# A change to a kernel

A Trainium2 kernel in Tile. Each change is traced through the code before it is run; then its result is given, and at the end why.

## The inputs

From the reference program:

~~~python
D_MODEL = 1024
BATCH = 1
SEQ = 256
DEPTH = 1
NSA_HEADS = 8
NSA_KV_GROUPS = 2
NSA_HPG = NSA_HEADS // NSA_KV_GROUPS
HEAD_DIM = 64
NSA_WIDTH = NSA_HEADS * HEAD_DIM
KV_WIDTH = NSA_KV_GROUPS * HEAD_DIM
CMP_BLOCK = 32
CMP_STRIDE = 16
CMP_HIDDEN = 128
SEL_BLOCK = 64
N_SEL = 16
WINDOW = 512
Q_BLOCK = 128
NSA_N_BRANCH = 3
ROPE_THETA = 500000.0
ROT_DIM = HEAD_DIM // 4
S5_WIDTH = 512
S5_GROUP_DIM = 16
S5_GROUPS = S5_WIDTH // S5_GROUP_DIM
S5_STATE = 64
N_MEM = 256
MEM_HEADS = 4
MEM_HEAD_DIM = 128
MEM_WIDTH = MEM_HEADS * MEM_HEAD_DIM
N_BRANCH = 3
N_EXPERTS = 32
TOP_K = 4
D_FF = 1024
SWIGLU_LIMIT = 7.0
SWIGLU_ALPHA = 1.702
MOE_BLOCK = 256
LN_EPS = 1e-5
DEEPNORM_ALPHA = (2 * DEPTH) ** 0.25
DEEPNORM_BETA = (8 * DEPTH) ** -0.25
SPLIT_WIDTHS = (NSA_WIDTH, KV_WIDTH, KV_WIDTH, KV_WIDTH, KV_WIDTH, KV_WIDTH, KV_WIDTH,
                NSA_HEADS * NSA_N_BRANCH, S5_WIDTH, MEM_WIDTH, N_BRANCH * D_MODEL)
IN_WIDTH = sum(SPLIT_WIDTHS)
F32 = jnp.float32
~~~

The reference program's inputs, by name, type and shape:

~~~text
x: float32 [1, 256, 1024]
mem: float32 [1, 256, 1024]
positions: int32 [1, 256]
ln_emb_g: float32 [1024]
ln_emb_b: float32 [1024]
w_in: float32 [1, 1024, 5400]
pe_k_cmp: float32 [1, 32, 64]
pe_v_cmp: float32 [1, 32, 64]
w_kcmp1: float32 [1, 32, 64, 128]
w_kcmp2: float32 [1, 128, 64]
w_vcmp1: float32 [1, 32, 64, 128]
w_vcmp2: float32 [1, 128, 64]
s5_a_re: float32 [1, 32, 64]
s5_a_im: float32 [1, 32, 64]
s5_log_dt: float32 [1, 32]
s5_b_re: float32 [1, 32, 64, 16]
s5_b_im: float32 [1, 32, 64, 16]
s5_c_re: float32 [1, 32, 16, 64]
s5_c_im: float32 [1, 32, 16, 64]
s5_d: float32 [1, 512]
w_s5_glu: float32 [1, 512, 2048]
w_mem_kv: float32 [1, 1024, 1024]
w_nsa_out: float32 [1, 512, 1024]
w_mem_out: float32 [1, 512, 1024]
w_o: float32 [1, 1024, 1024]
ln1_g: float32 [1, 1024]
ln1_b: float32 [1, 1024]
w_router: float32 [1, 1024, 32]
b_router: float32 [1, 32]
w_gate_up: float32 [1, 32, 1024, 2048]
b_gate_up: float32 [1, 32, 2048]
w_down: float32 [1, 32, 1024, 1024]
b_down: float32 [1, 32, 1024]
ln2_g: float32 [1, 1024]
ln2_b: float32 [1, 1024]
~~~

## The kernel

This version passes the check below. Parts that the changes do not touch are left out, as marked.

~~~python
import math
from contextlib import ExitStack
import numpy as np
import concourse.bass as bass
import concourse.tile as tile
from concourse import mybir
from concourse.bass import ds
from concourse.masks import make_identity
from concourse._compat import with_exitstack
F32 = mybir.dt.float32
F32R = mybir.dt.float32r
BF = mybir.dt.bfloat16
I32 = mybir.dt.int32
U32 = mybir.dt.uint32
AF = mybir.ActivationFunctionType
OP = mybir.AluOpType
AX = mybir.AxisListType
D = 1024
T = 256
NT = 2
KT = 8
NE = 32
DFF = 1024
HD = 64
ROT = 16
ROPE_THETA = 500000.0
LN_EPS = 1e-5
ALPHA = 2.0 ** 0.25
LIMIT = 7.0
SWIGLU_ALPHA = 1.702
NEG = -1e30
CLAMP = 1e20
TINY = float(np.finfo(np.float32).tiny)
MAGIC = 1.5 * 2.0 ** 23
TWO_PI = 2.0 * math.pi
C1 = 6.28125
C2 = float(np.float32(TWO_PI - C1))
C3 = float(np.float32(TWO_PI - C1 - float(np.float32(TWO_PI - C1))))
HEADS = [0, 4, 1, 5, 2, 6, 3, 7]
CAP = 64
PSUM = bass.MemoryType.PSUM
NU, NW, NS, NZ = 11, 3, 4, 4
PATTERN = "uuzzsuuuuwuwwuszssu"
ORDER = ("v0 P0 v1 k0 P1 k1 P2 V0 P3 V1 q0 q1 r0 e0 r1 P4 P5 m0 c0 m1 c1 e1 a0 a1 P6 a2 a3 b0 b1 P7 "
         "Y C b2 b3 N0 g0 N1 h0 h1 g1 g2 L1 B g3 N2 h2 s0 s1 h3 L1 L1 N3 s2 s3 o0 o1")
LOAD1, LOAD2, LOAD3 = 1, 1, 0
WOT = "uzsssuzu"
SUBS = "VGGG"
L1B = ["mm", "sc", "mm", "sc"]
BANKS = {"mm": 2, "tr": 2, "sc": 3, "av": 1}
WHERE = {"xT1": "s", "r": "s", "e": "z", "l1s": "s", "bf": "z", "pm": "u", "qms": "u"}
@with_exitstack
def block_kernel(ctx: ExitStack, tc: tile.TileContext, a: dict, out: bass.AP):
    nc = tc.nc
    V, S, G, PE = nc.vector, nc.scalar, nc.gpsimd, nc.tensor
    cp = ctx.enter_context(tc.tile_pool(name="cp", bufs=1))
    slots = ctx.enter_context(tc.tile_pool(name="slots", bufs=1))
    def big(name, shape, dt=F32, tag="u", bufs=NU):
        return slots.tile(shape, dt, tag=tag, name=name, bufs=bufs)
    def at(name):
        t = WHERE.get(name, "u")
        return dict(tag=t, bufs={"u": NU, "w": NW, "s": NS, "z": NZ}[t])
    def chunk(src, n=2048, k=1, tag="w", bufs=NW):
        t = slots.tile([128, 2048], F32, tag=tag, name="w", bufs=bufs)
        o = t[:, :n]
        nc.sync.dma_start(o if k == 1 else o.rearrange("p (k d) -> p k d", k=k), src)
        return t
    def tt(o, x, y, op):
        V.tensor_tensor(o, x, y, op=op)
    def gg(o, x, y, op):
        G.tensor_tensor(o, x, y, op=op)
    ident = cp.tile([128, 128], F32)
    make_identity(nc, ident)
    stack = cp.tile([128, NE], F32)
# ... lines 75 to 77 left out
    slot = cp.tile([128, 128], F32)
    G.iota(slot, pattern=[[0, 2], [1, CAP]], base=0, channel_multiplier=0, allow_small_or_imprecise_dtypes=True)
    posm = cp.tile([128, NT, NE], F32)
    gmat = cp.tile([128, NT, NE], F32)
    nblk = cp.tile([1, NE + 1], I32)
    lc = cp.tile([128, 2, KT], F32)
    hb2 = cp.tile([128, D], BF)
    count = cp.tile([1, NE], F32)
    cf = cp.tile([1, 3, NE], F32)
    late = cp.tile([128, 1], F32)
    def inv_sqrt(st, v, n=1):
        hv = st.tile([128, n], F32, tag="nr_h", name="nr_h")
        y = st.tile([128, n], F32, tag="nr_y", name="nr_y")
        w = st.tile([128, n], F32, tag="nr_w", name="nr_w")
        V.tensor_scalar(w.bitcast(I32), v.bitcast(I32), 1, None, op0=OP.logical_shift_right)
# ... lines 93 to 102 left out
    def normalise(src, dst, st):
        bs = st.tile([128, 2, 6], F32, tag="bs", name="bs")
        for i in range(2):
            V.bn_stats(bs[:, i, :], src[:, i * 512:(i + 1) * 512])
        mv = st.tile([128, 2], F32, tag="mv", name="mv")
        V.bn_aggr(mv, bs.rearrange("p a b -> p (a b)"))
        V.tensor_scalar(mv[:, 1:2], mv[:, 1:2], LN_EPS, None, op0=OP.add)
        rs = inv_sqrt(st, mv[:, 1:2])
        V.tensor_scalar(dst, src, mv[:, 0:1], rs, op0=OP.subtract, op1=OP.mult)
    def vectors(g, b):
        t = cp.tile([16, 128], F32, name="gb" + g.tensor.name)
        for i, s in enumerate((g, b)):
            nc.sync.dma_start(t[8 * i:8 * i + 8], s.rearrange("(r c) -> r c", r=8))
        return t
    def spread(t, i, p):
        for j in range(4):
            PE.matmul(p[:, j * 128:(j + 1) * 128], ident[0:16, 4 * i + j:4 * i + j + 1].to_broadcast([16, 128]), t,
                      start=True, stop=True)
        return p
    def load_gb(g, b):
        t = big("lgb", [128, 2, D])
        for i, s in enumerate((g, b)):
            nc.sync.dma_start(t[:, i, :], bass.AP(tensor=s.tensor, offset=s.offset, ap=[[0, 128], [1, D]]))
        return t
    share = [0]
    def load_chunk(e, c):
        tag = PATTERN[share[0] % len(PATTERN)]
        share[0] += 1
        if c < KT:
            src, k = a["w_gate_up"][e, c * 128:(c + 1) * 128, :], 1
        else:
            r = c - KT
            src, k = a["w_down"][e, r * 256:(r + 1) * 256, :].rearrange("(p i) d -> p (i d)", i=2), 1
        return chunk(src, k=k, tag=tag, bufs={"u": NU, "w": NW, "s": NS, "z": NZ}[tag])
    early = []
    def load_some(n):
        for _ in range(n):
            early.append(load_chunk(len(early) // 12, len(early) % 12))
    with ExitStack() as fx:
        fp = fx.enter_context(tc.tile_pool(name="fp", bufs=1, side="right"))
        f2 = fx.enter_context(tc.tile_pool(name="f2", bufs=2, side="right"))
        ps = fx.enter_context(tc.tile_pool(name="ps", bufs=1, space=PSUM))
        def bank(tag="mm", bufs=None):
            return ps.tile([128, 512], F32, tag=tag, name=tag, bufs=BANKS[tag])
        def split(dst, src, eng=None):
            hi, lo = dst
            S.activation(hi, src, AF.Copy)
            (eng or V).tensor_tensor(lo, src, hi.bitcast(F32), op=OP.subtract)
        def split_half(t, i, n=2048, tag="s", bufs=NS):
            m = n // 2
            hl = slots.tile([128, 2, 1024], F32R, tag=tag, name="hl", bufs=bufs)
            parts = [hl[:, j, :m] for j in range(2)]
            split(parts, t[:, i * m:(i + 1) * m])
            return parts
        def mm3(o, lhsT, rhs, start, stop):
            PE.matmul(o, lhsT(0), rhs(0), start=start, stop=False)
            PE.matmul(o, lhsT(0), rhs(1), start=False, stop=False)
            PE.matmul(o, lhsT(1), rhs(0), start=False, stop=stop)
        def load_rows(name):
            t = big(name, [128, NT, D])
            for i in range(NT):
                nc.sync.dma_start(t[:, i, :], a[name][i * 128:(i + 1) * 128, :])
            return t
        def small(name, shape, dt=F32):
            t = fp.tile(shape, dt, tag="s_" + name, name="s_" + name)
            nc.sync.dma_start(t, a[name])
            return t
        def transpose_rows(src, dst, t, n=KT, scale=None, tag="tr", eng=None):
            for k0 in range(0, n, 4):
                m = min(4, n - k0)
# ... lines 173 to 175 left out
                p3 = p[:, :m * 128].rearrange("p (k c) -> p k c", k=m)
                sl = lambda x: x[:, k0:k0 + m, t * 128:(t + 1) * 128]
                if isinstance(dst, list):
                    split([sl(x) for x in dst], p3)
                elif eng:
                    eng.tensor_copy(sl(dst), p3)
                else:
                    S.activation(sl(dst), p3, AF.Copy, scale=1.0 if scale is None else scale)
        def feature_major(src, xT, emit):
            def step(c):
                w = src(c, 2048)
                p = bank()
                w4 = w.rearrange("p (m k c) -> p m k c", m=2, k=KT)
                for m in range(2):
                    for k in range(KT):
                        PE.matmul(p[:, m * T:(m + 1) * T], w4[:, m, k, :], xT[:, k, :],
                                  start=k == 0, stop=k == KT - 1)
                emit(slice(2 * c, 2 * c + 2), p.rearrange("p (m t) -> p m t", m=2))
            return step
        def token_major(src, xT, n, emit):
            ps_ = []
            def step(c):
                if c == 0:
                    ps_.extend(bank() for _ in range(NT))
                w = src(c, 4 * n)
                w3 = w[:, :4 * n].rearrange("p (k c) -> p k c", k=4)
                for k in range(4 * c, 4 * c + 4):
                    for t in range(NT):
                        PE.matmul(ps_[t][:, :n], xT[:, k, t * 128:(t + 1) * 128], w3[:, k % 4, :],
                                  start=k == 0, stop=k == KT - 1)
                if c == 1:
                    for t in range(NT):
                        emit(t, ps_[t][:, :n])
            return step
        def dram(name):
            return lambda c, n: chunk(a[name][c], n)
        def copy_to(dst, scale=1.0):
            def emit(m, p):
                S.activation(dst[:, m], p, AF.Copy, scale=scale)
            return emit
        xin = load_rows("x")
        lec = small("ln_emb_gc", [128, 2, KT])
        mem = load_rows("mem")
        memk = [chunk(a["w_memk"][c]) for c in range(2)]
        w_u = [chunk(a["w_u"][0])]
        pos_i = small("positions", [128, NT], I32)
        lr = small("s5_a_re", [128, 16])
        li = small("s5_a_im", [128, 16])
        ldt = small("s5_log_dt", [128, 16])
        bcr = big("bcr", [128, 4, 512])
        c4 = [bcr[:, i, :].rearrange("p (j c) -> p j c", j=16) for i in range(4)]
        nc.sync.dma_start(c4[0], a["s5_c_re"])
        nc.sync.dma_start(c4[1], a["s5_c_im"])
        dsk = small("s5_d", [128, 4])
        w_u.append(chunk(a["w_u"][1], tag="z", bufs=NZ))
        b_in = chunk(a["s5_b"], n=1024, tag="z", bufs=NZ)
        mv = f2.tile([128, NT, 2], F32, tag="mv2", name="mv")
        for t in range(NT):
            bs = f2.tile([128, 2, 6], F32, tag="bs", name="bs")
# ... lines 235 to 237 left out
        var = f2.tile([128, NT], F32, tag="var", name="var")
        V.tensor_scalar(var, mv[:, :, 1], LN_EPS, None, op0=OP.add)
        rs = inv_sqrt(f2, var, NT)
        nmr = f2.tile([128, NT], F32, tag="nmr", name="nmr")
        V.scalar_tensor_tensor(nmr, mv[:, :, 0], -1.0, rs, op0=OP.mult, op1=OP.mult)
        memT = big("memT", [128, KT, T])
        for t in range(NT):
            transpose_rows(mem[:, t, :], memT, t, tag="sc")
        h = big("h", [128, NT, D])
        for i in range(2):
            for t in range(NT):
                o, x = (z[:, t, i * 512:(i + 1) * 512] for z in (h, xin))
                if t == 0:
                    V.tensor_scalar(o, x, mv[:, t, 0:1], rs[:, t:t + 1], op0=OP.subtract, op1=OP.mult)
                else:
                    S.activation(o, x, AF.Identity, scale=rs[:, t:t + 1], bias=nmr[:, t:t + 1])
        kvm = big("kvm", [128, 2048])
        kTm = kvm[:, :1024].rearrange("p (h k) -> p h k", h=4)
        vm = kvm[:, 1024:].rearrange("p (t k) -> p t k", t=NT)
        memk_step = feature_major(lambda c, n: memk[c], memT, copy_to(kTm))
        memk_step(0)
        hT = big("hT", [128, KT, T])
        for k0 in range(0, KT, 2):
# ... lines 261 to 272 left out
        uT = big("uT", [128, 4, T])
# ... lines 274 to 278 left out
        def embed(t):
            if t == 0:
                gb0.append(load_gb(a["ln_emb_g"], a["ln_emb_b"]))
            for i, op in enumerate((OP.mult, OP.add)):
                tt(h[:, t], h[:, t], gb0[0][:, i], op)
        gb0 = []
        tio = fp.tile([128, T], F32)
        G.iota(tio, pattern=[[1, T]], base=0, channel_multiplier=0, allow_small_or_imprecise_dtypes=True)
        def sm(name, n=16):
            return fp.tile([128, n], F32, name="z_" + name)
        def reduce_angle(th, n, name):
            k = sm(name + "k", n)
            V.tensor_scalar(k, th, 1.0 / TWO_PI, MAGIC, op0=OP.mult, op1=OP.add)
            V.tensor_scalar(k, k, MAGIC, None, op0=OP.subtract)
            r = sm(name + "r", n)
            V.scalar_tensor_tensor(r, k, -C1, th, op0=OP.mult, op1=OP.add)
            V.scalar_tensor_tensor(r, k, -C2, r, op0=OP.mult, op1=OP.add)
            V.scalar_tensor_tensor(r, k, -C3, r, op0=OP.mult, op1=OP.add)
            V.tensor_scalar(r, r, math.pi * (1 - 1e-7), -math.pi * (1 - 1e-7), op0=OP.min, op1=OP.max)
            return r
        def sincos(r, n, name):
            s, c = sm(name + "s", n), sm(name + "c", n)
            S.activation(s, r, AF.Sin)
            S.activation(c, r, AF.Sin, scale=0.5)
            tt(c, c, c, OP.mult)
            V.tensor_scalar(c, c, -2.0, 1.0, op0=OP.mult, op1=OP.add)
            return s, c
        step, lrs, mag, th = sm("step"), sm("lrs"), sm("mag"), sm("th")
# ... lines 307 to 315 left out
        V.tensor_scalar(abr, abr, 1.0, None, op0=OP.subtract)
# ... lines 317 to 338 left out
        tt(cim, cim, c4[1], OP.add)
        psi, psh, psl = sm("psi"), sm("psh"), sm("psl")
        V.tensor_scalar(psi, phi, 1.0 / TWO_PI, None, op0=OP.mult)
        V.tensor_scalar(psh, psi, MAGIC / 65536.0, MAGIC / 65536.0, op0=OP.add, op1=OP.subtract)
        V.scalar_tensor_tensor(psl, psh, TWO_PI, phi, op0=OP.mult, op1=OP.subtract)
        V.tensor_scalar(psl, psl, 1.0 / TWO_PI, None, op0=OP.mult)
        bT = b_in[:, :1024].rearrange("p (q i c) -> p q i c", q=4, i=2)
        invf = fp.tile([128, 8], F32)
        for i in range(8):
            G.memset(invf[:, i:i + 1], float(np.float32(ROPE_THETA) ** np.float32(-(2 * i) / ROT)))
        posf = fp.tile([128, NT], F32)
        V.tensor_copy(posf, pos_i)
        ang = fp.tile([128, NT * 8], F32)
# ... lines 352 to 354 left out
        mask = fp.tile([128, 256], F32)
        G.memset(mask, 0.0)
        G.affine_select(out=mask[:, 128:256], in_=mask[:, 128:256], pattern=[[-1, 128]],
                        compare_op=OP.is_ge, fill=NEG, base=0, channel_multiplier=1)
        cmask = fp.tile([128, NT, 16], F32)
# ... lines 360 to 363 left out
        wide = fp.tile([16, 240], F32)
        G.memset(wide, 0.0)
        G.tensor_copy(wide[:, 112:128], ident[0:16, 0:16])
        qk = big("qk", [128, NT, 14, HD])
        mis = big("mis", [128, 2048])
        vtok = mis[:, 0:816].rearrange("p (t k) -> p t k", t=NT)
        cvb = mis[:, 1024:1536].rearrange("p (i c) -> p i c", i=4)
        kT = mis[:, 1536:2048].rearrange("p (b k) -> p b k", b=2)
        qq = big("qq", [128, 2, 4, T])
        qT, qmT = qq[:, 0], qq[:, 1]
        half_pi = fp.tile([128, 1], F32)
        G.memset(half_pi, math.pi / 2)
        ybank = [None]
        def s5_pair(jp):
            q = jp // 2
            z4 = big("z4", [128, 4, 2, T], tag="z", bufs=NZ)
            v4 = big("v4", [128, 4, 2, T], tag="z", bufs=NZ)
            cw, sw, w0, w1 = (z4[:, i] for i in range(4))
            vr, vi, ph, sn = (v4[:, i] for i in range(4))
            for jj in range(2):
                S.activation(ph[:, jj, :], tio, AF.Copy, scale=psh[:, 2 * jp + jj:2 * jp + jj + 1])
            V.tensor_scalar(sn, ph, MAGIC, MAGIC, op0=OP.add, op1=OP.subtract)
            tt(ph, sn, ph, OP.subtract)
            for jj in range(2):
                j = 2 * jp + jj
                V.scalar_tensor_tensor(ph[:, jj, :], tio, psl[:, j:j + 1], ph[:, jj, :], op0=OP.mult, op1=OP.add)
            S.activation(sn, ph, AF.Sin, scale=-math.pi)
            S.activation(ph, ph, AF.Abs)
            S.activation(ph, ph, AF.Sin, scale=-math.pi, bias=half_pi)
            S.activation(cw, sn, AF.Square, scale=math.sqrt(2.0))
            S.activation(cw, cw, AF.Copy, scale=-1.0, bias=1.0)
            V.scalar_tensor_tensor(sw, sn, 2.0, ph, op0=OP.mult, op1=OP.mult)
            bu = [bank("sc", 3) for _ in range(2)]
            for ri in range(2):
                for jj in range(2):
                    r0 = 32 * (2 * (jp % 2) + jj)
                    PE.matmul(bu[jj][:, ri * T:(ri + 1) * T], bT[r0:r0 + 32, q, ri, :], uT[r0:r0 + 32, q, :],
                              start=True, stop=True)
            for jj in range(2):
                tt(vr[:, jj, :], bu[jj][:, :T], cw[:, jj, :], OP.mult)
                tt(w0[:, jj, :], bu[jj][:, T:], sw[:, jj, :], OP.mult)
                tt(vi[:, jj, :], bu[jj][:, T:], cw[:, jj, :], OP.mult)
                tt(w1[:, jj, :], bu[jj][:, :T], sw[:, jj, :], OP.mult)
            tt(vr, vr, w0, OP.add)
            tt(vi, vi, w1, OP.subtract)
            for v_ in (vr, vi):
                for jj in range(2):
                    mb = mag[:, 2 * jp + jj:2 * jp + jj + 1].to_broadcast([128, T])
                    V.tensor_tensor_scan(v_[:, jj, :], mb, v_[:, jj, :], 0.0, op0=OP.mult, op1=OP.add)
            tt(w0, sw, vi, OP.mult)
            tt(w1, sw, vr, OP.mult)
            tt(vr, cw, vr, OP.mult)
            tt(vi, cw, vi, OP.mult)
            tt(vr, vr, w0, OP.subtract)
            tt(vi, vi, w1, OP.add)
            if jp % 2 == 0:
                ybank[0] = bank("av", 1)
            y = ybank[0]
            for m_, v_, st in ((cre, vr, True), (cim, vi, False)):
                for jj in range(2):
                    r0 = 32 * (2 * (jp % 2) + jj)
                    PE.matmul(y[r0:r0 + 32, :T], m_[:, 2 * jp + jj, :], v_[:, jj, :], start=st, stop=not st)
            if jp % 2:
                V.scalar_tensor_tensor(yT[:, q, :], uT[:, q, :], dsk[:, q:q + 1], y[:, :T], op0=OP.mult, op1=OP.add)
        memv_step = token_major(dram("w_memv"), memT, 512, copy_to(vm))
        pek = small("pe_k_cmp", [128, 16])
# ... lines 430 to 432 left out
        def emit_q(t, p):
            S.activation(qk[:, t, 0:8, :], p.rearrange("p (h d) -> p h d", d=HD), AF.Copy)
        def emit_k(t, p):
            S.activation(qk[:, t, 8:14, :], p.rearrange("p (h d) -> p h d", d=HD), AF.Copy)
        k_step = token_major(dram("w_k"), hT, 384, emit_k)
        v_step = token_major(dram("w_v"), hT, 408, copy_to(vtok))
        q_step = token_major(dram("w_q"), hT, 512, emit_q)
        gn = fp.tile([128, NT, 24], F32)
        def rope(t):
            rot = qk[:, t, :, 0:16].rearrange("p h (x i) -> p h x i", x=2)
            cb = rcos[:, None, None, t * 8:(t + 1) * 8].to_broadcast([128, 14, 2, 8])
            sb = rsin[:, None, None, t * 8:(t + 1) * 8].to_broadcast([128, 14, 2, 8])
            ra = f2.tile([128, 14, 2, 8], F32, tag="ra", name="ra", bufs=1)
            rb = f2.tile([128, 14, 2, 8], F32, tag="rb", name="rb", bufs=1)
            tt(ra, rot, cb, OP.mult)
            tt(rb, rot, sb, OP.mult)
            tt(rot[:, :, 0, :], ra[:, :, 0, :], rb[:, :, 1, :], OP.subtract)
            tt(rot[:, :, 1, :], ra[:, :, 1, :], rb[:, :, 0, :], OP.add)
            transpose_rows(qk[:, t, 10:14, :].rearrange("p h d -> p (h d)"), kT, t, 2)
            transpose_rows(qk[:, t, 0:8, :].rearrange("p h d -> p (h d)"), qT, t, 4, scale=HD ** -0.5)
        qm_step = feature_major(dram("w_qm"), hT, copy_to(qmT, 128 ** -0.5))
        pms = []
        def mem_head(hh):
            if hh == 0:
                pms.append(big("pm", [128, 4, NT, T], **at("pm")))
            pm = pms[0][:, hh]
            mx = f2.tile([128, 2], F32, tag="mx", name="mx")
            sums = f2.tile([128, 2], F32, tag="sums", name="sums")
            sc = bank("sc", 3)
            s3 = sc.rearrange("p (t k) -> p t k", t=2)
            for t in range(NT):
                PE.matmul(s3[:, t, :], qmT[:, hh, t * 128:(t + 1) * 128], kTm[:, hh, :], start=True, stop=True)
            V.tensor_reduce(mx, s3, axis=AX.X, op=OP.max, negate=True)
            for t in range(NT):
                S.activation(pm[:, t, :], s3[:, t, :], AF.Exp, bias=mx[:, t:t + 1], accum_out=sums[:, t:t + 1])
            V.reciprocal(sums, sums)
            for t in range(NT):
                V.tensor_scalar(pm[:, t, :], pm[:, t, :], sums[:, t:t + 1], None, op0=OP.mult)
            p = bank("tr")
            for kk in range(2):
                for t in range(NT):
                    n = kk * 2 + t
                    PE.transpose(p[:, n * 128:(n + 1) * 128], pm[:, t, kk * 128:(kk + 1) * 128], ident)
            pt = f2.tile([128, 4, 128], F32, tag="pTm", name="pt", bufs=1)
            S.activation(pt, p.rearrange("p (n c) -> p n c", n=4), AF.Copy)
            av = bank("av", 1)
            for kk in range(2):
                PE.matmul(av[:, :T], vm[:, kk, hh * 128:(hh + 1) * 128],
                          pt[:, 2 * kk:2 * kk + 2, :].rearrange("p n c -> p (n c)"), start=kk == 0, stop=kk == 1)
            S.activation(qmT[:, hh, :], av[:, :T], AF.Copy)
        hidT = fp.tile([128, 2, 2, 16], F32)
        hx = fp.tile([128, 2, 2, 16], F32)
        def compress(wi):
            pe, name = ((pek, "w_kcmp1"), (pev, "w_vcmp1"))[wi]
            p = bank("tr")
            for g in range(2):
                for t in range(NT):
                    src = qk[:, t, 8 + g, :] if wi == 0 else vtok[:, t, g * HD:(g + 1) * HD]
                    for hi in range(2):
                        PE.matmul(p[hi * HD:(hi + 1) * HD, (g * 2 + t) * 128:(g * 2 + t + 1) * 128], src, ident,
                                  start=True, stop=True)
            p4 = p.rearrange("d (g c s) -> d g s c", g=2, s=16)
            xa = fp.tile([128, 16, 2, 16], F32, tag="xa", name="xa")
            G.memset(xa[:, :, :, 15:16], 0.0)
            for g in range(2):
                for hi in range(2):
                    r = slice(hi * HD, (hi + 1) * HD)
                    tt(xa[r, :, g, 0:15], p4[r, g, :, hi:hi + 15],
                       pe[r, :, None].to_broadcast([HD, 16, 15]), OP.add)
            w = chunk(a[name])
            hp = bank("tr")
            for s in range(16):
# ... lines 505 to 507 left out
            hs = fp.tile([128, 128], F32, tag="hs", name="hs")
            S.activation(hs, hp[:, :128], AF.Copy)
            p2 = bank("tr")
            PE.matmul(p2[:, :32], hs, stack, start=True, stop=True)
            S.activation(hidT[:, wi], p2[:, :32].rearrange("p (g c) -> p g c", g=2), AF.Copy)
        ckT = fp.tile([128, 15], F32)
        cv = fp.tile([16, 128], F32)
# ... lines 515 to 532 left out
        pcT = fp.tile([128, NT, 128], F32)
        def cmp_scores(t):
            pc = fp.tile([128, 8, 16], F32, tag="pc", name="pc")
            V.memset(pc, 0.0)
            sc = [bank("sc", 3) for _ in range(2)]
            for hh in range(8):
                i, g = divmod(hh, 2)
                PE.matmul(sc[g][:, i * 16:i * 16 + 15], qT[g * 64:(g + 1) * 64, i, t * 128:(t + 1) * 128],
                          ckT[g * 64:(g + 1) * 64, :], start=True, stop=True)
            for g in range(2):
                tt(pc.rearrange("p (i g) c -> p g i c", g=2)[:, g, :, 0:15],
                   sc[g][:, :64].rearrange("p (i c) -> p i c", i=4)[:, :, 0:15],
                   cmask[:, None, t, 0:15].to_broadcast([128, 4, 15]), OP.add)
            mx = f2.tile([128, 8], F32, tag="cmx", name="cmx")
            pv = pc[:, :, 0:15]
            V.tensor_reduce(mx, pv, axis=AX.X, op=OP.max)
            V.tensor_scalar(mx, mx, -CLAMP, None, op0=OP.max)
            tt(pv, pv, mx[:, :, None].to_broadcast([128, 8, 15]), OP.subtract)
            S.activation(pv, pv, AF.Exp)
            sm8 = f2.tile([128, 8], F32, tag="csm", name="csm")
            V.tensor_reduce(sm8, pv, axis=AX.X, op=OP.add)
            V.tensor_scalar(sm8, sm8, TINY, None, op0=OP.max)
            V.reciprocal(sm8, sm8)
            tt(sm8, sm8, gn[:, t, :].rearrange("p (h b) -> p h b", b=3)[:, :, 0], OP.mult)
            tt(pv, pv, sm8[:, :, None].to_broadcast([128, 8, 15]), OP.mult)
            p = bank("tr")
            PE.transpose(p[:, :128], pc.rearrange("p h c -> p (h c)"), ident)
            S.activation(pcT[:, t, :], p[:, :128], AF.Copy)
        def nsa_pair(i):
            prs = big("pr", [128, 1536], tag="z", bufs=NZ)
            pr = {}
            for t in range(NT):
                nk = 128 * (t + 1)
                scs = []
                for g in range(2):
                    sc = bank("sc", 3)
                    s3 = sc[:, :2 * nk].rearrange("p (b k) -> p b k", b=2)
                    PE.matmul(s3, qT[g * 64:(g + 1) * 64, i, t * 128:(t + 1) * 128],
                              kT[g * 64:(g + 1) * 64, :, 0:nk], start=True, stop=True)
                    scs.append(s3)
                for g in range(2):
                    hh = 2 * i + g
                    o = 512 * t + g * 2 * nk
                    pr_ = prs[:, o:o + 2 * nk].rearrange("p (b k) -> p b k", b=2)
                    pr[g, t] = pr_
                    mx = f2.tile([128, 2], F32, tag="mx", name="mx")
                    sums = f2.tile([128, 2], F32, tag="sums", name="sums")
                    tt(pr_, scs[g], mask[:, None, 256 - nk:256].to_broadcast([128, 2, nk]), OP.add)
                    V.tensor_reduce(mx, pr_, axis=AX.X, op=OP.max, negate=True)
                    for b in range(2):
                        S.activation(pr_[:, b, :], pr_[:, b, :], AF.Exp, bias=mx[:, b:b + 1],
                                     accum_out=sums[:, b:b + 1])
                    V.tensor_scalar(sums, sums, TINY, None, op0=OP.max)
                    V.reciprocal(sums, sums)
                    tt(sums, sums, gn[:, t, hh * 3 + 1:hh * 3 + 3], OP.mult)
                    for b in range(2):
                        V.tensor_scalar(pr_[:, b, :], pr_[:, b, :], sums[:, b:b + 1], None, op0=OP.mult)
            av = bank("av", 1)
            PE.matmul(av[:, :T], cvb[:, i, :], pcT.rearrange("p t c -> p (t c)"), start=True, stop=False,
                      skip_group_check=True)
            for b in range(2):
                pts = []
                for g in range(2):
                    p = bank("tr")
                    for n, (t, kk) in enumerate(((0, 0), (1, 0), (1, 1))):
                        PE.transpose(p[:, n * 128:(n + 1) * 128], pr[g, t][:, b, kk * 128:(kk + 1) * 128], ident)
                    pt = f2.tile([128, 3, 128], F32, tag="pT", name="pt", bufs=3)
                    S.activation(pt, p[:, :384].rearrange("p (n c) -> p n c", n=3), AF.Copy)
                    pts.append(pt)
                vb = 128 * (1 + b)
                for kk in range(2):
                    for g in range(2):
                        o = av[g * 64:(g + 1) * 64]
                        PE.matmul(o[:, kk * 128:T], vtok[:, kk, vb + g * 64:vb + g * 64 + 64],
                                  pts[g][:, 2 * kk:2 + kk, :], start=False, stop=(b == 1 and kk == 1),
                                  skip_group_check=True)
            S.activation(qT[:, i, :], av[:, :T], AF.Copy)
        def gate_step(b, dst, func=AF.Copy, scale=1.0):
            return feature_major(lambda c, n: chunk(a["w_g"][4 * b + c], n), hT,
                                 lambda m, p: S.activation(dst[:, m], p, func, scale=scale))
        g1_step, g2_step, g0_step = gate_step(1, macc), gate_step(2, th2), gate_step(0, th0, AF.Tanh, 0.5)
        ysTs = []
        def s5_done():
            S.activation(gn, vtok[:, :, 384:408], AF.Tanh, scale=0.5)
            V.tensor_scalar(gn, gn, 0.5, 0.5, op0=OP.mult, op1=OP.add)
            gelu2(nc, yT, yT, ysc)
            ys = big("ys", [128, 2, 4, T], F32R)
            ysTs.extend((ys[:, 0], ys[:, 1]))
            split(ysTs, yT)
            S.activation(macc, macc, AF.Tanh, scale=0.5)
        nc.sync.dma_start(lc, a["ln1_gc"])
        wr = small("w_router", [128, KT, NE])
        brt = small("b_router", [128, NE])
        onesf = fp.tile([128, 128], F32)
        G.memset(onesf, 1.0)
        wb = fp.tile([128, KT, NE], F32, tag="xa", name="wb")
        wbs = fp.tile([128, NE], F32)
        gg(wb, wr, lc[:, 1, :, None].to_broadcast([128, KT, NE]), OP.mult)
        V.tensor_reduce(wbs, wb.rearrange("p k e -> p e k"), axis=AX.X, op=OP.add)
        gg(wr, wr, lc[:, 0, :, None].to_broadcast([128, KT, NE]), OP.mult)
        pb_ = bank("tr")
        PE.matmul(pb_[:, :NE], onesf, wbs, start=True, stop=True)
        tt(brt, brt, pb_[:, :NE], OP.add)
        bias = big("bias", [128, 2 * DFF + 2 * D], BF)
        def prepare_biases():
            for n, o, w in (("b_gate_up", 0, 2 * DFF), ("b_down", 2 * DFF, D)):
                bf = big("bf", [128, w], **at("bf"))
                for i in range(4):
                    nc.sync.dma_start(bf[32 * i:32 * i + 32], a[n])
                b = bias[:, o:o + w]
                S.activation(b, bf, AF.Copy)
                G.memset(b[32:64], 0.0)
                for r in (64, 96):
                    tt(bf[r:128], bf[r:128], b[r:128], OP.subtract)
                    S.activation(b[r:128], bf[r:128], AF.Copy)
        def product(w4, x, p):
            for mi in range(2):
                for k in range(4):
                    mm3(p[:, mi * T:(mi + 1) * T], lambda i: w4[i][:, mi, k, :], lambda i: x[i][:, k, :],
                        k == 0, k == 3)
            return p.rearrange("p (m t) -> p m t", m=2)
        def half(w, i):
            return [x.rearrange("p (m k c) -> p m k c", m=2, k=4) for x in split_half(w, i)]
# ... lines 656 to 671 left out
        def s5_out(c):
            w = chunk(a["w_s5_glu"][c])
            pa, pb = (product(half(w, i), ysTs, bank()) for i in range(2))
            m = slice(2 * c, 2 * c + 2)
            if c % 2 == 0:
                e2.append(big("e2", [128, 4, 2, T], **at("e")))
            e0, e1 = (e2[-1][:, 2 * (c % 2) + i] for i in range(2))
            S.activation(e0, pb, AF.Tanh, scale=0.25)
            V.scalar_tensor_tensor(e1, e0, 1.0, pa, op0=OP.add, op1=OP.mult)
            V.scalar_tensor_tensor(macc[:, m], macc[:, m], 1.0, e1, op0=OP.add, op1=OP.mult)
        def cmp_all():
            compressed()
            for t in range(NT):
                cmp_scores(t)
# ... lines 686 to 698 left out
        def nsa_out(m2):
            if m2 % 2 == 0:
                wn.append(chunk(a["w_nsa_out"][m2 // 2]))
            m = slice(2 * m2, 2 * m2 + 2)
            p = product(half(wn[-1], m2 % 2), qTs, bank())
            if m2 == 0:
                es.append(big("e", [128, 4, 2, T], **at("e")))
            e = es[-1][:, m2]
            V.scalar_tensor_tensor(e, th0[:, m], 1.0, p, op0=OP.add, op1=OP.mult)
            tt(e, e, macc[:, m], OP.add)
            split([z_[:, m, :] for z_ in mgT], e)
        load_some(LOAD1)
        gb1 = vectors(a["ln1_g"], a["ln1_b"])
        eio = fp.tile([128, NE], F32)
        G.iota(eio, pattern=[[1, NE]], base=0, channel_multiplier=0, allow_small_or_imprecise_dtypes=True)
        onesb = fp.tile([128, 128], BF)
        G.tensor_copy(onesb, onesf)
        G.affine_select(out=onesf, in_=onesf, pattern=[[1, 128]], compare_op=OP.is_gt, fill=0.0, base=0,
                        channel_multiplier=-1)
        before = fp.tile([128, 128], BF)
# ... lines 719 to 721 left out
        def project(t, n, k):
            mm3(pz[t][n], lambda j: mgT[j][:, k, t * 128:(t + 1) * 128],
                lambda j: wo[k][j][:, n * 512:(n + 1) * 512], k == 0, k == KT - 1)
        def load_wo(c):
            w = chunk(a["w_o"][c])
            for i in range(2):
                k = len(wo)
                wo.append(split_half(w, i, tag=WOT[k], bufs={"u": NU, "s": NS, "z": NZ}[WOT[k]]))
# ... lines 730 to 761 left out
        selb = fp.tile([128, NT, NE], BF)
        for t in range(NT):
            zt = h[:, t, :]
            hs = [(slice(n * 512, (n + 1) * 512), zt[:, n * 512:(n + 1) * 512]) for n in range(2)]
            bs = f2.tile([128, 2, 6], F32, tag="bs", name="bs")
# ... lines 767 to 769 left out
            mv = f2.tile([128, 2], F32, tag="mv", name="mv")
# ... lines 771 to 781 left out
            lt = f2.tile([128, 128], F32, tag="lt", name="lt")
# ... lines 783 to 785 left out
            lgt = f2.tile([128, NE], F32, tag="lgt", name="lgt")
            tt(lgt, p[:, :NE], brt, OP.add)
            v8 = f2.tile([128, 8], F32, tag="v8", name="v8")
            i8 = f2.tile([128, 8], U32, tag="i8", name="i8")
            f8 = f2.tile([128, 8], F32, tag="f8", name="f8")
# ... lines 791 to 793 left out
            eq = f2.tile([128, 4, NE], F32, tag="eq", name="eq")
            sel = f2.tile([128, NE], F32, tag="sel", name="sel")
# ... lines 796 to 804 left out
            e4 = f2.tile([128, 4], F32, tag="e4", name="e4")
            nm = f2.tile([128, 2], F32, tag="nm", name="nm")
# ... lines 807 to 823 left out
    def residual(x):
        V.tensor_scalar(late, x, ALPHA, ALPHA, op0=OP.min, op1=OP.max)
        for i in range(2):
            for t in range(NT):
                at = acc[:, t, i * 512:(i + 1) * 512]
                V.scalar_tensor_tensor(at, at, late, l1s[:, i], op0=OP.mult, op1=OP.mult)
                V.scalar_tensor_tensor(at, l1s[:, 2 + i], ALPHA, at, op0=OP.mult, op1=OP.add)
    def further_blocks(x):
        for b in range(3):
            V.tensor_scalar(cf[:, b, :], count, float(CAP * (b + 1)), None, op0=OP.is_gt)
        tt(cf[:, 0, :], cf[:, 0, :], cf[:, 1, :], OP.add)
        tt(cf[:, 0, :], cf[:, 0, :], cf[:, 2, :], OP.add)
        V.tensor_reduce(cf[:, 1, 0:1], cf[:, 0, :], axis=AX.X, op=OP.max)
        V.tensor_copy(nblk[:, :NE], cf[:, 0, :])
        V.tensor_copy(nblk[:, NE:], cf[:, 1, 0:1])
    main = ctx.enter_context(ExitStack())
    mp = main.enter_context(tc.tile_pool(name="mp", bufs=2, side="right"))
    pm = main.enter_context(tc.tile_pool(name="pm", bufs=1, space=PSUM))
    def expert(mp, pm, gu, dn, pick_e, pos_e, gate_e, slots, then=None, last=None):
        sel = mp.tile([128, CAP], BF, tag="sel", name="sel")
        G.tensor_copy(sel, pick_e.to_broadcast([128, CAP]))
        oh = mp.tile([128, NT, CAP], BF, tag="oh", name="oh")
        og = mp.tile([128, NT, 128], F32, tag="og", name="og")
# ... lines 847 to 849 left out
        xT = mp.tile([128, KT, CAP], F32, tag="xT", name="xT")
        for i in range(2):
            ks = slice(4 * i, 4 * i + 4)
            xg = pm.tile([128, 4, CAP], F32, tag=f"xg{i}", name="xg", bufs=1)
# ... lines 854 to 864 left out
        pw = pm.tile([128, 512], F32, tag="pt", name="pw", bufs=2)
        for t in range(NT):
            PE.transpose(pw[:, t * 128:(t + 1) * 128], og[:, t, :], ident)
        ohT = mp.tile([128, 256], F32R, tag="ohT", name="ohT")
        gs = mp.tile([128, 1], F32, tag="gs", name="gs")
        V.tensor_scalar(ohT, pw[:, :256], 0.0, None, op0=OP.is_gt)
        V.tensor_reduce(gs, pw[:, :256], axis=AX.X, op=OP.max)
        pg = pm.tile([128, 512], F32, tag="pg", name="pg", bufs=1)
        pl = pm.tile([128, 512], F32, tag="pl", name="pl", bufs=1)
        def up(p_, o, lhsT, w, start, stop):
            for hf in range(2):
                PE.matmul(p_[hf * 64:(hf + 1) * 64, :], lhsT, w[:, o + hf * 512:o + (hf + 1) * 512],
                          start=start, stop=stop)
# ... lines 878 to 885 left out
        gc = mp.tile([128, 512], F32, tag="gc", name="gc", bufs=1)
        sg = mp.tile([128, 512], F32, tag="sg", name="sg", bufs=1)
        lin = mp.tile([128, 512], F32, tag="lin", name="lin", bufs=1)
        pt = pm.tile([128, 512], F32, tag="pt", name="pt", bufs=2)
        aT = mp.tile([128, 512], F32, tag="aT", name="aT", bufs=1)
# ... lines 891 to 903 left out
        pys = [pm.tile([128, 512], F32, tag=tag, name="py", bufs=1) for tag in ("pg", "pl")]
        for hf, py in enumerate(pys):
# ... lines 906 to 912 left out
        for hf, py in enumerate(pys):
            y2 = mp.tile([128, 2, 512], F32R, tag=f"ys{hf}", name="ys", bufs=1)
# ... lines 915 to 917 left out
        def combine():
            for hf in range(2):
                for t in range(NT):
                    pc = pm.tile([128, 512], F32, tag="pc", name="pc", bufs=2)
                    for i in range(2):
                        PE.matmul(pc, ohT[:, t * 128:(t + 1) * 128], ys[hf][:, i], start=i == 0, stop=i == 1)
                    o = acc[:, t, hf * 512:(hf + 1) * 512]
                    tt(o, o, pc, OP.add)
# ... lines 926 to 928 left out
    for e in range(NE):
        cs = [early[c + 12 * e] if c + 12 * e < len(early) else load_chunk(e, c) for c in range(12)]
        gw, dw = cs[:KT], cs[KT:]
        if e == NE - 1:
            l2 = big("l2", [128, 2, 2, 512])
            for i in range(4):
                S.activation(l2[:, i // 2, i % 2], spread(gb2, i, pm.tile(
# ... lines 936 to 941 left out
    fin = ctx.enter_context(tc.tile_pool(name="fin", bufs=1))
    bs = fin.tile([128, NT, 2, 6], F32)
    def statistics():
        for i in range(2):
            for t in range(NT):
                V.bn_stats(bs[:, t, i, :], acc[:, t, i * 512:(i + 1) * 512])
    statistics()
    with tc.If(nc.values_load(nblk[0:1, NE:NE + 1], min_val=0, max_val=3) > 0):
        with tc.For_i(0, NE) as e, ExitStack() as ox:
            op = ox.enter_context(tc.tile_pool(name="op", bufs=1))
            opm = ox.enter_context(tc.tile_pool(name="opm", bufs=1, space=PSUM))
            pos_e = op.tile([128, NT], F32, name="pos_e")
            gate_e = op.tile([128, NT], F32, name="gate_e")
            pick_e = op.tile([128, 1], F32, name="pick_e")
# ... lines 956 to 960 left out
            with tc.For_i(0, nb):
                V.tensor_scalar(pos_e, pos_e, float(CAP), None, op0=OP.subtract)
                dws = {}
                def gu(k):
                    return chunk(a["w_gate_up"][ds(e, 1), k * 128:(k + 1) * 128, :].rearrange("e p f -> p (e f)"))
                def dn(k, c):
                    if c == 0 and k % 2 == 0:
                        src = a["w_down"][ds(e, 1), k * 128:(k + 2) * 128, :]
                        dws[k // 2] = chunk(src.rearrange("e (p i) f -> p (e i f)", i=2))
                    return dws[k // 2][:, k % 2 * 1024 + c * 512:k % 2 * 1024 + (c + 1) * 512]
                expert(op, opm, gu, dn, pick_e, lambda t: pos_e[:, t:t + 1], lambda t: gate_e[:, t:t + 1], slot)()
        statistics()
    mv = fin.tile([128, NT, 2], F32)
# ... lines 974 to 976 left out
    nmu = fin.tile([128, NT], F32)
    V.tensor_scalar(nmu, mv[:, :, 0], -1.0, None, op0=OP.mult)
    for t, i, o in quarters[:3]:
        S.activation(o, o, AF.Identity, bias=nmu[:, t:t + 1])
        gg(o, o, l2[:, 0, i], OP.mult)
    var = fin.tile([128, NT], F32)
    V.tensor_scalar(var, mv[:, :, 1], LN_EPS, None, op0=OP.add)
    rs = inv_sqrt(fin, var, NT)
    for t, i, o in quarters:
        if (t, i) == (1, 1):
            V.scalar_tensor_tensor(o, o, nmu[:, t:t + 1], l2[:, 0, i], op0=OP.add, op1=OP.mult)
        V.scalar_tensor_tensor(o, o, rs[:, t:t + 1], l2[:, 1, i], op0=OP.mult, op1=OP.add)
        (S if t else nc.sync).dma_start(out[t * 128:(t + 1) * 128, i * 512:(i + 1) * 512], o)
def gelu2(nc, dst, x, s):
    V, S = nc.vector, nc.scalar
    V.tensor_tensor(s, x, x, op=OP.mult)
    V.tensor_scalar(s, s, 0.044715, 1.0, op0=OP.mult, op1=OP.add)
    V.tensor_tensor(s, s, x, op=OP.mult)
    S.activation(s, s, AF.Tanh, scale=math.sqrt(2.0 / math.pi))
    V.scalar_tensor_tensor(dst, s, 1.0, x, op0=OP.add, op1=OP.mult)
def layouts(inp):
    f = {k: np.asarray(v) for k, v in inp.items()}
    w_in = f["w_in"][0]
    def fm(w, m_per):
        K, M = w.shape
        x = w.reshape(K // 128, 128, M // 128 // m_per, m_per, 128)
        return x.transpose(2, 1, 3, 0, 4).reshape(M // 128 // m_per, 128, -1)
    def tm(w, k_per):
        K, N = w.shape
        x = w.reshape(K // 128 // k_per, k_per, 128, N)
        return x.transpose(0, 2, 1, 3).reshape(K // 128 // k_per, 128, -1)
    q = w_in[:, 0:512].reshape(D, 8, HD)[:, HEADS].reshape(D, 512)
    kc, vc, ks, vs, kw, vw = (w_in[:, 512 + 128 * i:640 + 128 * i] for i in range(6))
    gn = w_in[:, 1280:1304].reshape(D, 8, 3)[:, HEADS].reshape(D, 24)
    wm = f["w_mem_kv"][0]
    g2 = lambda x: x.reshape(16, 2, 64).transpose(1, 2, 0).reshape(128, 16)
    def bd(x):
        _, r, c = x.shape
        o = np.zeros((2, r, 16, 2, c), x.dtype)
        x = x.reshape(16, 2, r, c)
        for g in range(2):
            o[g, :, :, g, :] = x[:, g].transpose(1, 0, 2)
        return o.reshape(2 * r, 16, 2 * c)
    d = {
        "x": f["x"][0], "mem": f["mem"][0],
        "positions": f["positions"].reshape(NT, 128).T,
        "ln_emb_g": f["ln_emb_g"], "ln_emb_b": f["ln_emb_b"],
        "ln_emb_gc": np.stack([f[n].reshape(KT, 128).T for n in ("ln_emb_g", "ln_emb_b")], axis=1),
        "w_memk": fm(wm[:, :512], 2), "w_memv": tm(wm[:, 512:], 4),
        "w_u": fm(w_in[:, 1304:1816], 2), "w_qm": fm(w_in[:, 1816:2328], 2), "w_g": fm(w_in[:, 2328:], 2),
        "w_q": tm(q, 4), "w_k": tm(np.concatenate([kc, ks, kw], 1), 4),
        "w_v": tm(np.concatenate([vc, vs, vw, gn], 1), 4),
        "s5_a_re": g2(f["s5_a_re"][0]), "s5_a_im": g2(f["s5_a_im"][0]),
        "s5_log_dt": np.repeat(f["s5_log_dt"][0].reshape(16, 2).T, 64, axis=0),
        "s5_b": np.stack([bd(f[n][0].transpose(0, 2, 1)) for n in ("s5_b_re", "s5_b_im")])
                .reshape(2, 32, 4, 4, 128).transpose(3, 1, 2, 0, 4).reshape(128, 1024),
# ... lines 1033 to 1052 left out
def kernel(**inputs):
    import concourse.bacc as bacc
    from concourse.bass_utils import run_bass_kernel_spmd
    arrays = {f"in_{k}": v for k, v in layouts(inputs).items()}
    nc = bacc.Bacc("TRN2", target_bir_lowering=False, num_devices=1)
    a = {k[3:]: nc.dram_tensor(k, v.shape, mybir.dt.from_np(v.dtype), kind="ExternalInput").ap()
         for k, v in arrays.items()}
    out = nc.dram_tensor("out_0", (T, D), F32, kind="ExternalOutput").ap()
    with tile.TileContext(nc, schedule_with_timeline_sim=True) as tc:
        block_kernel(tc, a, out)
    r = run_bass_kernel_spmd(nc, [arrays], core_ids=[0])
    return r.results[0]["out_0"].reshape(1, T, D)
~~~

## The check

Each version is built for the chip and then run in the instruction-level simulator with its race detector on. The run must end, and the outputs must be finite and agree with the reference within bounds. A version can fail by a data race, a semaphore race, a deadlock, NaN or inf, wrong values, a read of memory that it has not written, or a refusal by the build. The simulator fills memory that was never written with NaN and refuses most reads of bytes that still belong to an earlier tile. Tile gives a tile its slot at its first write; tiles of one tag take their slots in the order in which the code first writes them, while other ready work may be reordered; a deadlock over slots is found when the kernel is built.

## Change 1, to the kernel above

~~~diff
--- before.py
+++ after.py
@@ -41,7 +41,7 @@
 PSUM = bass.MemoryType.PSUM
 NU, NW, NS, NZ = 11, 3, 4, 4
 PATTERN = "uuzzsuuuuwuwwuszssu"
-ORDER = ("v0 P0 v1 k0 P1 k1 P2 V0 P3 V1 q0 q1 r0 e0 r1 P4 P5 m0 c0 m1 c1 e1 a0 a1 P6 a2 a3 b0 b1 P7 "
+ORDER = ("v0 P0 v1 k0 P1 k1 P2 V0 P3 V1 q0 q1 r0 e0 r1 P4 P5 m0 m1 e1 a0 c0 a1 P6 c1 a2 a3 P7 b0 b1 "
          "Y C b2 b3 N0 g0 N1 h0 h1 g1 g2 L1 B g3 N2 h2 s0 s1 h3 L1 L1 N3 s2 s3 o0 o1")
 LOAD1, LOAD2, LOAD3 = 1, 1, 0
 WOT = "uzsssuzu"
@@ -213,10 +213,11 @@
             def emit(m, p):
                 S.activation(dst[:, m], p, AF.Copy, scale=scale)
             return emit
+        mem = load_rows("mem")
+        memk = [chunk(a["w_memk"][0])]
         xin = load_rows("x")
         lec = small("ln_emb_gc", [128, 2, KT])
-        mem = load_rows("mem")
-        memk = [chunk(a["w_memk"][c]) for c in range(2)]
+        memk.append(chunk(a["w_memk"][1]))
         w_u = [chunk(a["w_u"][0])]
         pos_i = small("positions", [128, NT], I32)
         lr = small("s5_a_re", [128, 16])
@@ -373,6 +374,8 @@
         qT, qmT = qq[:, 0], qq[:, 1]
         half_pi = fp.tile([128, 1], F32)
         G.memset(half_pi, math.pi / 2)
+        magic = fp.tile([128, 1], F32)
+        G.memset(magic, MAGIC)
         ybank = [None]
         def s5_pair(jp):
             q = jp // 2
@@ -381,9 +384,10 @@
             cw, sw, w0, w1 = (z4[:, i] for i in range(4))
             vr, vi, ph, sn = (v4[:, i] for i in range(4))
             for jj in range(2):
-                S.activation(ph[:, jj, :], tio, AF.Copy, scale=psh[:, 2 * jp + jj:2 * jp + jj + 1])
-            V.tensor_scalar(sn, ph, MAGIC, MAGIC, op0=OP.add, op1=OP.subtract)
-            tt(ph, sn, ph, OP.subtract)
+                sc_ = psh[:, 2 * jp + jj:2 * jp + jj + 1]
+                S.activation(ph[:, jj, :], tio, AF.Copy, scale=sc_)
+                S.activation(sn[:, jj, :], tio, AF.Identity, scale=sc_, bias=magic)
+            V.scalar_tensor_tensor(ph, sn, MAGIC, ph, op0=OP.subtract, op1=OP.subtract)
             for jj in range(2):
                 j = 2 * jp + jj
                 V.scalar_tensor_tensor(ph[:, jj, :], tio, psl[:, j:j + 1], ph[:, jj, :], op0=OP.mult, op1=OP.add)
@@ -397,13 +401,13 @@
             for ri in range(2):
                 for jj in range(2):
                     r0 = 32 * (2 * (jp % 2) + jj)
-                    PE.matmul(bu[jj][:, ri * T:(ri + 1) * T], bT[r0:r0 + 32, q, ri, :], uT[r0:r0 + 32, q, :],
+                    PE.matmul(bu[ri][:, jj * T:(jj + 1) * T], bT[r0:r0 + 32, q, ri, :], uT[r0:r0 + 32, q, :],
                               start=True, stop=True)
-            for jj in range(2):
-                tt(vr[:, jj, :], bu[jj][:, :T], cw[:, jj, :], OP.mult)
-                tt(w0[:, jj, :], bu[jj][:, T:], sw[:, jj, :], OP.mult)
-                tt(vi[:, jj, :], bu[jj][:, T:], cw[:, jj, :], OP.mult)
-                tt(w1[:, jj, :], bu[jj][:, :T], sw[:, jj, :], OP.mult)
+            br_, bi_ = (x.rearrange("p (j t) -> p j t", j=2) for x in bu)
+            tt(vr, br_, cw, OP.mult)
+            tt(w0, bi_, sw, OP.mult)
+            tt(vi, bi_, cw, OP.mult)
+            tt(w1, br_, sw, OP.mult)
             tt(vr, vr, w0, OP.add)
             tt(vi, vi, w1, OP.subtract)
             for v_ in (vr, vi):
@@ -467,7 +471,7 @@
                 S.activation(pm[:, t, :], s3[:, t, :], AF.Exp, bias=mx[:, t:t + 1], accum_out=sums[:, t:t + 1])
             V.reciprocal(sums, sums)
             for t in range(NT):
-                V.tensor_scalar(pm[:, t, :], pm[:, t, :], sums[:, t:t + 1], None, op0=OP.mult)
+                S.activation(pm[:, t, :], pm[:, t, :], AF.Copy, scale=sums[:, t:t + 1])
             p = bank("tr")
             for kk in range(2):
                 for t in range(NT):
@@ -570,23 +574,27 @@
                     PE.matmul(s3, qT[g * 64:(g + 1) * 64, i, t * 128:(t + 1) * 128],
                               kT[g * 64:(g + 1) * 64, :, 0:nk], start=True, stop=True)
                     scs.append(s3)
+                mx = f2.tile([128, 4], F32, tag="mx4", name="mx")
+                sums = f2.tile([128, 4], F32, tag="sums4", name="sums")
                 for g in range(2):
-                    hh = 2 * i + g
                     o = 512 * t + g * 2 * nk
-                    pr_ = prs[:, o:o + 2 * nk].rearrange("p (b k) -> p b k", b=2)
-                    pr[g, t] = pr_
-                    mx = f2.tile([128, 2], F32, tag="mx", name="mx")
-                    sums = f2.tile([128, 2], F32, tag="sums", name="sums")
-                    tt(pr_, scs[g], mask[:, None, 256 - nk:256].to_broadcast([128, 2, nk]), OP.add)
-                    V.tensor_reduce(mx, pr_, axis=AX.X, op=OP.max, negate=True)
+                    pr[g, t] = prs[:, o:o + 2 * nk].rearrange("p (b k) -> p b k", b=2)
                     for b in range(2):
-                        S.activation(pr_[:, b, :], pr_[:, b, :], AF.Exp, bias=mx[:, b:b + 1],
-                                     accum_out=sums[:, b:b + 1])
-                    V.tensor_scalar(sums, sums, TINY, None, op0=OP.max)
-                    V.reciprocal(sums, sums)
-                    tt(sums, sums, gn[:, t, hh * 3 + 1:hh * 3 + 3], OP.mult)
+                        V.tensor_tensor_reduce(pr[g, t][:, b], scs[g][:, b], mask[:, 256 - nk:256], 1.0, -3e38,
+                                               op0=OP.add, op1=OP.max, accum_out=mx[:, 2 * g + b:2 * g + b + 1])
+                V.tensor_scalar(mx, mx, -1.0, None, op0=OP.mult)
+                for g in range(2):
                     for b in range(2):
-                        V.tensor_scalar(pr_[:, b, :], pr_[:, b, :], sums[:, b:b + 1], None, op0=OP.mult)
+                        c = slice(2 * g + b, 2 * g + b + 1)
+                        S.activation(pr[g, t][:, b], pr[g, t][:, b], AF.Exp, bias=mx[:, c], accum_out=sums[:, c])
+                V.tensor_scalar(sums, sums, TINY, None, op0=OP.max)
+                V.reciprocal(sums, sums)
+                s4 = sums.rearrange("p (g b) -> p g b", g=2)
+                tt(s4, s4, gn[:, t, :].rearrange("p (h b) -> p h b", b=3)[:, 2 * i:2 * i + 2, 1:3], OP.mult)
+                for g in range(2):
+                    for b in range(2):
+                        c = slice(2 * g + b, 2 * g + b + 1)
+                        S.activation(pr[g, t][:, b], pr[g, t][:, b], AF.Copy, scale=sums[:, c])
             av = bank("av", 1)
             PE.matmul(av[:, :T], cvb[:, i, :], pcT.rearrange("p t c -> p (t c)"), start=True, stop=False,
                       skip_group_check=True)
@@ -607,9 +615,21 @@
                                   pts[g][:, 2 * kk:2 + kk, :], start=False, stop=(b == 1 and kk == 1),
                                   skip_group_check=True)
             S.activation(qT[:, i, :], av[:, :T], AF.Copy)
+        hTs = []
         def gate_step(b, dst, func=AF.Copy, scale=1.0):
-            return feature_major(lambda c, n: chunk(a["w_g"][4 * b + c], n), hT,
-                                 lambda m, p: S.activation(dst[:, m], p, func, scale=scale))
+            def step(c):
+                if not hTs:
+                    hTs.extend(big("hT" + n, [128, KT, T], F32R) for n in "hl")
+                    split(hTs, hT)
+                w = chunk(a["w_g"][4 * b + c])
+                p = bank()
+                for i in range(2):
+                    w3 = [x.rearrange("p (k c) -> p k c", k=KT) for x in split_half(w, i)]
+                    for k in range(KT):
+                        mm3(p[:, i * T:(i + 1) * T], lambda j: w3[j][:, k, :], lambda j: hTs[j][:, k, :],
+                            k == 0, k == KT - 1)
+                S.activation(dst[:, 2 * c:2 * c + 2], p.rearrange("p (m t) -> p m t", m=2), func, scale=scale)
+            return step
         g1_step, g2_step, g0_step = gate_step(1, macc), gate_step(2, th2), gate_step(0, th0, AF.Tanh, 0.5)
         ysTs = []
         def s5_done():
@@ -989,8 +1009,8 @@
         (S if t else nc.sync).dma_start(out[t * 128:(t + 1) * 128, i * 512:(i + 1) * 512], o)
 def gelu2(nc, dst, x, s):
     V, S = nc.vector, nc.scalar
-    V.tensor_tensor(s, x, x, op=OP.mult)
-    V.tensor_scalar(s, s, 0.044715, 1.0, op0=OP.mult, op1=OP.add)
+    S.activation(s, x, AF.Square)
+    S.activation(s, s, AF.Copy, scale=0.044715, bias=1.0)
     V.tensor_tensor(s, s, x, op=OP.mult)
     S.activation(s, s, AF.Tanh, scale=math.sqrt(2.0 / math.pi))
     V.scalar_tensor_tensor(dst, s, 1.0, x, op0=OP.add, op1=OP.mult)
~~~

### Trace

1. The hunks, in order.
- H1: ORDER moves c0, c1, P7 later.
- H2: `mem` and `memk[0]` load before `xin`; tags "u", "w".
- H3: new `magic` [128,1] in `fp`.
- H4: phase rounding in `s5_pair`; `sn` written by ScalarE.
- H5: the `bu` matmul output changes from `bu[jj][:, ri*T]` to `bu[ri][:, jj*T]`; two "sc" banks; four wide multiplies.
- H6: `mem_head` scaling moves to ScalarE.
- H7: `nsa_pair` uses `tensor_tensor_reduce`, tags "mx4", "sums4" [128,4].
- H8: `gate_step` uses `mm3`, two F32R tiles of tag "u", `split_half` on tag "s".
- H9: two `gelu2` ops move to ScalarE.

2. H1. Do producers still precede consumers? The table mapping letters to steps is left out. In the printed order q0 q1 r0 r1 still precede c0, and c0, c1, P7 all stand before Y and C. P0..P7 keep their relative order, so `ybank[0]` is allocated by P6 and closed by P7. Between P6 and P7 now stand c1, a2, a3; before stood a2, a3, b0, b1. The printed `compress` uses only "tr" banks, so c1 adds no "av" user in that window. The window already held a2 and a3 and now holds no more of their kind. Which function those letters call cannot be settled from the printed lines.

3. H2. The "w" tiles are first written as memk[0], memk[1], w_u[0]: three tiles for NW = 3, the same sequence. The "u" tiles swap `x` and `mem`, two of 11 slots. Each DMA writes its tile before `transpose_rows(mem...)` and `memk_step(0)` read it. Closed.

4. H3 and H4. `G.memset(magic, MAGIC)` writes the bias before the first `s5_pair` reads it. The new `sn` is tio·psh + MAGIC. The Trainium skill, "ScalarE: Activation LUTs", states that scale and bias are applied as one fused multiply-add, and both may be per-partition operands. `psh` is rounded with MAGIC/65536 = 192, so it is a multiple of 2^-16. With tio ≤ 255 (8 bits) the product is exact for psh of order one, so the fused and the two-step sums agree. Then `(sn - MAGIC) - ph` is round(ph) − ph, the old value. `sn` now holds the offset value, but `S.activation(sn, ph, AF.Sin, scale=-math.pi)` overwrites it before any further read. The values are unchanged.

5. H5, the matmul loop by hand. `r0 = 32 * (2 * (jp % 2) + jj)`; both operands have 32 partitions starting at r0, and the output covers 128 partitions × 256 columns (`bT` free size c = 128).
- jp = 0, old: (ri0,jj0) row 0 → bu[0][:, 0:256]; (ri0,jj1) row 32 → bu[1][:, 0:256]; (ri1,jj0) row 0 → bu[0][:, 256:512]; (ri1,jj1) row 32 → bu[1][:, 256:512]. Each bank is written by one row tile only.
- jp = 0, new: (ri0,jj0) row 0 → bu[0][:, 0:256]; (ri0,jj1) row 32 → bu[0][:, 256:512]; (ri1,jj0) row 0 → bu[1][:, 0:256]; (ri1,jj1) row 32 → bu[1][:, 256:512].
- jp = 3 (middle) and jp = 7 (last): rows 64 and 96, the same pairing, both into bu[ri].

6. Do two row tiles now write one bank at once? A tile [128,512] fp32 is one 2 KiB bank on all four quadrants. The first two matmuls are neighbours on TensorE, use row groups 0 and 32, and write the same bank on all 128 partitions. The Trainium skill, "TensorE: Matmul & The Clock Gate", states that matmuls start and end in program order, but that K=32 matmuls in distinct row groups run concurrently, starting about 4 ns apart. The Trainium skill, "PSUM — Partial Sum Buffer", states that different row tiles cannot access one bank at the same time, that software has to synchronise them, and that such writes raised the collision error at four or more fp32 columns. Here each has 256.

7. Does anything order the pair? The column ranges 0:256 and 256:512 are disjoint. Tile gives two TensorE instructions on one bank queue order only, which does not keep row tiles apart; a PSUM tile per row tile does. The old index `bu[jj]` supplied that, and the change removes it. Both matmuls of the pair read already loaded `bT` and `uT`, and no line places a wait between them. This is an unordered PSUM bank conflict, first at P0, the second ORDER entry, and again in every pair.

8. H5, values. Each matmul has `start=True, stop=True`; a later start clears bits, not data, so the first half survives. `br_` is bu[0] as [128,2,256], indexed by jj, matching `cw`, `vr`. Each `tt` has one PSUM input. The arithmetic would be right without the conflict.

9. H6. `AF.Copy` with a per-partition scale is already the form of `S.activation(ph..., AF.Copy, scale=psh...)`; `sums` is written by `accum_out` and `V.reciprocal` first. All operands are SBUF fp32. Closed.

10. H7. For t = 0, nk = 128, o = 0 and 256; for t = 1, nk = 256, o = 512 and 1024, ending at 1536, the size of `prs`. All four columns of `mx` are written by `accum_out` before the negation; `sums` likewise before the clamp. Gate columns: head 2i+g, branches 1:3 give hh·3+1 and hh·3+2, as before. The seed −3e38 lies below NEG. One input is PSUM, one SBUF. The Trainium skill does not say how `tensor_tensor_reduce` orders its scalars or whether the builder accepts the call; this stays open. The score matmuls of row tiles 0 and 64 keep separate `sc` banks.

11. H8. `hT` is [128,8,256] fp32, 8 KiB per partition, the slot size, so no slot grows. Two more "u" tiles live from the first gate step to the last. The live count against NU = 11 depends on left-out lines and cannot be formed. Each `split_half` takes one "s" slot, released after its 24 matmuls. Half i is m = i, [128, 8, 128], matching the `fm` layout. Group i = 0 ends before group i = 1 starts, K = 128, one row tile. `split(hTs, hT)` writes hi and lo before `mm3` reads. A slot deadlock at build is possible, not shown.

12. H9. `Square`, then `Copy` with scale 0.044715 and immediate bias 1.0, gives 0.044715·x² + 1, the old value; `s` is written before it is read. Closed.

13. Weighing. The bank conflict of steps 5 to 7 follows from printed lines and arises on every schedule, at the first `s5_pair`. A slot deadlock from H8 or a refusal of the H7 call would come earlier, at build, but neither is established. A build check could also refuse the conflict itself. The forecast is a PSUM bank conflict between row tiles, reported as a data race.

Verdict before the run: it fails with a data race (chance of passing: 17 in 100).

### Result

The version failed with a data race.

~~~text
PsumBankConflict: PSUM bank conflict (core 0): PE WRITE(sc_456) and the earlier PE WRITE(sc_456) both use PSUM bank 2, partitions 0-31, and nothing orders them: the earlier instruction is PE instruction #106 and engine PE is only synchronized with PE instructions through #96. PSUM collision: two Tensor Engine matmuls from different row tiles (stationary operands at SBUF partitions 0 and 32, tiling mode 32x128) write the same PSUM bank quadrant (partitions 0-127 and 0-127) without ordering. The PE array runs different row tiles of one tiling mode concurrently; on trn2 this is NRT error 1004 (PSUM_COLLISION) at 4 or more fp32 columns per matmul and silently wrong sums at 1-2 columns.
Prior Instruction I-458 :  PE Matmult wait:S[DMAHW0_49]>=48 out=[dt.float32@sc_456_set:[[512, 128], [1, 256]]] in=[dt.float32@uT_229_set:[[1024, 32], [1, 256]], dt.float32@w_118_set:[[2048, 32], [1, 128]]] start_tensor_calc=True stop_tensor_calc=True tile_size=(32, 128) tile_position=(0, 0) 
Current Instruction I-459 :  PE Matmult out=[dt.float32@sc_456_set+256:[[512, 128], [1, 256]]] in=[dt.float32@uT_229_set+32768:[[1024, 32], [1, 256]], dt.float32@w_118_set+65536:[[2048, 32], [1, 128]]] start_tensor_calc=True stop_tensor_calc=True tile_size=(32, 128) tile_position=(32, 0)  update:S[PE_49]+=2
~~~

## Trying a fix

Steps 5 to 7 found it: sc_456 is `bu[0]`, I-458 and I-459 its `jj` = 0 and 1 writes, from partitions 0 and 32, at offsets 0 and 256. Each row tile needs its own bank; pairing ri within that bank keeps four wide multiplies.

~~~diff
--- before.py
+++ after.py
@@ -382,5 +382,5 @@
             z4 = big("z4", [128, 4, 2, T], tag="z", bufs=NZ)
             v4 = big("v4", [128, 4, 2, T], tag="z", bufs=NZ)
-            cw, sw, w0, w1 = (z4[:, i] for i in range(4))
+            cw, sw, w1, w0 = (z4[:, i] for i in range(4))
             vr, vi, ph, sn = (v4[:, i] for i in range(4))
             for jj in range(2):
@@ -402,11 +402,10 @@
                 for jj in range(2):
                     r0 = 32 * (2 * (jp % 2) + jj)
-                    PE.matmul(bu[ri][:, jj * T:(jj + 1) * T], bT[r0:r0 + 32, q, ri, :], uT[r0:r0 + 32, q, :],
+                    PE.matmul(bu[jj][:, ri * T:(ri + 1) * T], bT[r0:r0 + 32, q, ri, :], uT[r0:r0 + 32, q, :],
                               start=True, stop=True)
-            br_, bi_ = (x.rearrange("p (j t) -> p j t", j=2) for x in bu)
-            tt(vr, br_, cw, OP.mult)
-            tt(w0, bi_, sw, OP.mult)
-            tt(vi, bi_, cw, OP.mult)
-            tt(w1, br_, sw, OP.mult)
+            for jj in range(2):
+                b3 = bu[jj].rearrange("p (r t) -> p r t", r=2)
+                tt(v4[:, 0:2, jj, :], b3, cw[:, None, jj, :].to_broadcast([128, 2, T]), OP.mult)
+                tt(z4[:, 2:4, jj, :], b3, sw[:, None, jj, :].to_broadcast([128, 2, T]), OP.mult)
             tt(vr, vr, w0, OP.add)
             tt(vi, vi, w1, OP.subtract)
~~~

Each `bu[jj]` is now written by one row tile. The first product gives vr and vi; the second gives br·sw and bi·sw, which the swapped names call w1 and w0. Four multiplies of 512 columns remain, with no new tile or bank. The build had already accepted the slots and `tensor_tensor_reduce`. Left open are the values of that call and of the split gates, and any race beyond the first pair; a pass is likely. Chance of passing: 80 in 100.

The patched version passed the check.

The run confirms the build, the values and the absence of a reported race for the whole patched version, which was not run on a chip. The patch cures the fault: each bank again takes one row tile. It keeps four 512-column multiplies per pair, paired over `ri` instead of `jj`, and gives up nothing else of the change. The other hunks passed only together, so none is proven alone.

## Why change 1 failed

The rule that decides is on the PSUM page that step 6 cites: different row tiles cannot write one quadrant of a bank at the same time, and software has to order such writes. Before the change the index `bu[jj]` gave each row tile its own bank. The `y[r0:r0 + 32, :T]` matmuls share a bank, but as column tiles on disjoint quadrants, which that page allows. A chip would be harmed too, since the matmuls are well above the width at which trn2 reports the collision.

The trace in hindsight. Steps 5 to 7 decided it. Step 1 is false on one point: it says ORDER moves P7 later, but P7 moves earlier, from after `b0 b1` to before them; of the three, only c0 and c1 move later. Step 2 lists the new window between P6 and P7 correctly, and the slip does not touch the fault. Step 2 left open which functions the ORDER letters call, and step 7's "first at P0" leaned on the same left-out table; tile positions 0 and 32 give an even `jp`, and the `uT` offsets 0 and 32768 (32 rows of 1024) give `q` = 0, so the pair in the message is `jp` = 0. Step 4 assumed `psh` of order one, from left-out lines. Step 11 could not form the "u" count. The first result settles both build doubts of steps 10 and 11: the kernel was built and ran, so `tensor_tensor_reduce` was accepted and no slot deadlock arose. The pass of the patched version then shows its values within bounds and no further reported fault behind the first.

To carry over. When a change re-indexes the PSUM outputs of matmuls with K below 128 whose operands start at different partitions, list row tile, bank and quadrants for each matmul: two row tiles that write the same quadrant of one bank with nothing to order them can collide even on disjoint columns.
